# A change to a kernel

A Trainium2 kernel in Tile for eight cores. Each change is traced through the code before it is run; then its result is given, and at the end why.

## The inputs

From the reference program:

~~~python
D_MODEL = 1024
BATCH = 1
SEQ = 256
DEPTH = 2
GRID_W = 64
CTX_LEN = 256
N_EVEN = (DEPTH + 1) // 2
N_ODD = DEPTH // 2
EPS = 1e-6
CONV_CH = D_MODEL // 2
CONV_W = 3
NA_HEADS = 8
NA_HEAD_DIM = D_MODEL // 2 // NA_HEADS
NA_DIM = NA_HEADS * NA_HEAD_DIM
WIN_H = 8
WIN_W = 16
EVEN_IN = 3 * CONV_CH + 3 * NA_DIM
EVEN_OUT = CONV_CH + NA_DIM
RET_HEADS = 4
RET_QK_DIM = D_MODEL // RET_HEADS
RET_V_DIM = 2 * RET_QK_DIM
RET_CHUNK = 128
RET_QK = RET_HEADS * RET_QK_DIM
RET_V = RET_HEADS * RET_V_DIM
ODD_IN = 2 * RET_QK + 2 * RET_V
ROPE_BASE = 10000.0
N_GROUPS = 4
EXPERTS_PER_GROUP = 8
EXPERT_HIDDEN = D_MODEL // 4
TOP_K_IN_GROUP = 2
GROUP_HIDDEN = EXPERTS_PER_GROUP * EXPERT_HIDDEN
kernel_name = 'hybrid_dit_shortconv_natten_retnet_hmoe'
_drawn_inputs = setup_float32
def setup_float32(seed: int = 0) -> dict:
    key = jax.random.key(0)
    ks = jax.random.split(key, 24)
    f32 = jnp.float32
    D = D_MODEL
    def nrm(k, shape, s):
        return jax.random.normal(k, shape, f32) * s
    decay_base = -(5.0 + jnp.arange(RET_HEADS, dtype=f32)) * math.log(2.0)
    return {
        'x': nrm(ks[0], (BATCH, SEQ, D), 1.0),
        'c': nrm(ks[1], (BATCH, D), 1.0),
        'ctx': nrm(ks[2], (BATCH, CTX_LEN, D), 1.0),
        'c_ctx': nrm(ks[3], (D,), 1.0),
        'ada_w': nrm(ks[4], (DEPTH, D, 6 * D), 0.5 * D ** -0.5),
        'ada_b': nrm(ks[5], (DEPTH, 6 * D), 0.02),
        'norm1_g': 1.0 + nrm(ks[6], (DEPTH, D), 0.02),
        'norm2_g': 1.0 + nrm(ks[7], (DEPTH, D), 0.02),
        'w_in_e': nrm(ks[8], (N_EVEN, D, EVEN_IN), D ** -0.5),
        'conv_w': nrm(ks[9], (N_EVEN, CONV_W, CONV_CH), CONV_W ** -0.5),
        'na_rpb': nrm(ks[10], (N_EVEN, NA_HEADS, 2 * WIN_H - 1, 2 * WIN_W - 1), 0.1),
        'w_out_e': nrm(ks[11], (N_EVEN, EVEN_OUT, D), EVEN_OUT ** -0.5),
        'w_in_o': nrm(ks[12], (N_ODD, D, ODD_IN), D ** -0.5),
        'ret_decay_f': decay_base + nrm(ks[13], (N_ODD, RET_HEADS), 0.05),
        'ret_decay_b': decay_base + nrm(ks[14], (N_ODD, RET_HEADS), 0.05),
        'w_out_o': nrm(ks[15], (N_ODD, RET_V, D), RET_V ** -0.5),
        'router_gw': nrm(ks[16], (DEPTH, D, N_GROUPS), D ** -0.5),
        'router_gb': nrm(ks[17], (DEPTH, N_GROUPS), 0.01),
        'router_ew': nrm(ks[18], (DEPTH, D, N_GROUPS * EXPERTS_PER_GROUP), D ** -0.5),
        'router_eb': nrm(ks[19], (DEPTH, N_GROUPS * EXPERTS_PER_GROUP), 0.01),
        'moe_w1': nrm(ks[20], (DEPTH, N_GROUPS, D, GROUP_HIDDEN), D ** -0.5),
        'moe_w3': nrm(ks[21], (DEPTH, N_GROUPS, D, GROUP_HIDDEN), D ** -0.5),
        'moe_w2': nrm(ks[22], (DEPTH, N_GROUPS, GROUP_HIDDEN, D), EXPERT_HIDDEN ** -0.5),
        'final_g': 1.0 + nrm(ks[23], (D,), 0.02),
    }
def setup_float32(seed=0):
    import zlib
    import numpy as np
    out = dict(_drawn_inputs(seed))
    spreads = {}
    factors = {'norm1_g': 3.565,
     'norm2_g': 3.814,
     'na_rpb': 36.029,
     'router_gb': 27.945,
     'router_eb': 18.453,
     'final_g': 8.645}
    for name, (base, spread) in spreads.items():
        noise = np.random.default_rng([zlib.crc32(name.encode()), seed]).standard_normal(out[name].shape)
        drawn = base * np.exp(spread * noise) if base else spread * noise
        out[name] = jnp.asarray(drawn.astype(out[name].dtype))
    for name, factor in factors.items():
        out[name] = (out[name] * factor).astype(out[name].dtype)
    return out
def setup_inputs():
    return {k: jnp.asarray(v).astype(jnp.bfloat16) for k, v in setup_float32(0).items()}
~~~

## The kernel

This version passes the check below. Parts that the changes do not touch are left out, as marked.

~~~python
import contextlib
import numpy as np
import concourse.bass as bass
from concourse import mybir
F16 = mybir.dt.float16
BF = mybir.dt.bfloat16
F32 = mybir.dt.float32
I32 = mybir.dt.int32
ACT = mybir.ActivationFunctionType
OP = mybir.AluOpType
AX = mybir.AxisListType
GROUPS = [list(range(8))]
# ... lines 13 to 29 left out
def _consts():
# ... lines 31 to 72 left out
    off = {}
    cols = 0
    for n in order:
        off[n] = (cols, c[n].shape[1])
# ... lines 77 to 94 left out
    for row in range(34):
        bias = row >= 32
        hr = row - 32 if bias else row // 2 % 2
        sx = row % 2
        sel[row, 0] = (h == hr) & (((t >= 2) == (sx == 1)) | bias)
        for cc in range(2):
            sel[row, 1 + cc] = (q1 == 2 * hr + cc) & (sx == 0 or bias)
        sel[row, 3 + hr] = sx == 0 or bias
# ... lines 103 to 113 left out
    return arr, efb, off, f32, selr.reshape(34, 11 * 128).astype(np.float16)
def kernel(tc, ins, outs):
    nc = tc.nc
    arr, efb_np, off, f32arr, selr_np = _consts()
    d_c16 = nc.inline_tensor(arr, name="kc16")
# ... lines 119 to 121 left out
    SYNC = mybir.DependencyInfo(mybir.DependencyClass.Sync, mybir.DependencyReason.DATA)
    with (
        tc.sbuf_pool(name="wts", bufs=1) as wp,
# ... lines 125 to 127 left out
        tc.tile_pool(name="dr", bufs=1, space=bass.MemoryType.DRAM) as dp,
    ):
        def psum(shape, dt=F32):
            return pp.tile(shape, dt, name="ps", tag="ps")
        sp_pid = nc.sync.partition_id()
# ... lines 133 to 135 left out
        def load(out, in_, depth=3, after=None):
            d = nc.sync.dma_start(out=out, in_=in_)
            if depth and len(loads) >= depth:
                tc.add_manual_dep(d.ins, loads[-depth].ins.name, SYNC, reason="bounded prefetch")
            if after is not None:
                tc.add_manual_dep(d.ins, after.ins.name, SYNC, reason="behind the exchange")
            loads.append(d)
            return d
        c16 = wp.tile([128, arr.shape[1]], F16, name="c16")
        def K(n, lo=0, hi=None):
            o, w = off[n]
            return c16[:, o + lo : o + (w if hi is None else hi)]
# ... lines 148 to 151 left out
        region.enter_context(tc.manual_schedule(engines={ET.SP}))
        warmth = ap.tile([128, 1], F32, name="warmth")
        nc.vector.memset(warmth[:], 0.0)
        cvec = ap.tile([128, 2], BF, name="cvec")
        nc.sync.dma_start(out=cvec[:, 0:1], in_=ins["c"][0, :].rearrange("(p o) -> p o", o=1))
# ... lines 157 to 169 stand in the diff
        ada = wp.tile([128, 2, 6144], BF, name="ada", tag="A")
        adw = ins["ada_w"].rearrange("l p n -> p l n")
        load(ada[:, 0, 0:2048], adw[:, 0, 0:2048], depth=0)
        x_sb = ap.tile([128, 4, 1024], BF, name="x_sb", tag="X1")
        load(x_sb[:, 0:2], ins["x"][0].rearrange("(t p) d -> p t d", p=128), depth=0)
        nc.sync.dma_start(out=c16[:, 0:128], in_=d_c16[:, 0:128])
        bn = ap.tile([24, 128], BF, name="bn")
        nc.gpsimd.dma_start(out=bn[0:16], in_=ins["ada_b"][0, 0:2048].rearrange("(r p) -> r p", p=128))
        nc.gpsimd.dma_start(out=bn[16:24], in_=ins["norm1_g"][0].rearrange("(r p) -> r p", p=128))
        cw = ap.tile([128, 3], BF, name="cw")
        nc.vector.memset(cw[:], 0.0)
        nc.gpsimd.dma_start(out=cw[64:128], in_=ins["conv_w"][0].rearrange("j c -> c j"))
        wie = wp.tile([128, 8, 6, 64], BF, name="wie", tag="wie")
        wiev = ins["w_in_e"][0].rearrange("(k p) (s c) -> p k s c", p=128, s=6)
        def load_wie(dst, src, after=None):
            load(wie[:, :, dst, :], wiev[:, :, src, bass.ds(sp_pid * 64, 64)], depth=0, after=after)
# ... lines 186 to 189 left out
        def power(out, x, e, add=EPS):
            if add is not None:
                nc.vector.tensor_scalar(out=out, in0=x, scalar1=add, scalar2=None, op0=OP.add)
                x = out
            return nc.gpsimd.tensor_tensor(out, x, e[0 : out.shape[0], 0 : out.shape[1]], op=OP.pow)
        onesb = ap.tile([1, 128], BF, name="onesb")
        nc.vector.memset(onesb[:], 1.0)
        scv = ap.tile([128, 1], F32, name="scv")
        nc.vector.memset(scv[0:64], 0.125)
        nc.vector.memset(scv[64:128], 1.0)
        def warm0(n):
# ... lines 201 to 207 stand in the diff
        nc.vector.scalar_tensor_tensor(out=s2[:], in0=th_c[:], scalar=1.0, in1=cvec[:], op0=OP.add, op1=OP.mult)
        zs = ap.tile([128, 46], F16, name="zs")
        nc.vector.memset(zs[:], 0.0)
        nc.vector.tensor_scalar(out=zs[:, 22:24], in0=s2[:], scalar1=0.5, scalar2=None, op0=OP.mult)
# ... lines 212 to 224 stand in the diff
        nc.vector.tensor_copy(m0[:], p0[:].rearrange("p n s -> p (n s)"))
        m0a = ap.tile([128, 8, 32], F32, name="m0a")
# ... lines 227 to 233 stand in the diff
        nc.sync.dma_start(out=c16[:, 128:NA], in_=d_c16[:, 128:NA])
        bias0 = ap.tile([128, 2, 4, 64], BF, name="bias0", tag="qkr")
        for qt in range(2):
            for q2 in range(2):
                row = 7 - 2 * qt - q2
                src = rpb_d[row : row + 4, :]
                v = bass.AP(tensor=src.tensor, offset=src.offset, ap=[[1, 64], [128, 4], [1, 64]])
                nc.sync.dma_start(out=bias0[64 * q2 : 64 * q2 + 64, qt], in_=v)
        for i in range(2):
            load(ada[:, 0, 2048 + 2048 * i : 4096 + 2048 * i], adw[:, 0, 2048 + 2048 * i : 4096 + 2048 * i])
        woe = wp.tile([128, 1024], BF, name="woe")
        load(woe[0:64], ins["w_out_e"][0, bass.ds(sp_pid * 64 + 512, 64), :])
        load(woe[64:128], ins["w_out_e"][0, bass.ds(sp_pid * 64, 64), :])
        selr = ap.tile([34, 11, 128], F16, name="selr")
        c32 = wp.tile([128, 9, 128], F32, name="c32")
        ngr = ap.tile([8, 512], BF, name="ngr")
        rw = ap.tile([128, 2, 8, 36], BF, name="rw")
        rb = ap.tile([1, 2, 36], BF, name="rb")
        xo = ap.tile([128, 512], BF, name="xo")
        def small_loads(after):
            g = nc.gpsimd
            d = g.dma_start(out=selr[:].rearrange("p n f -> p (n f)"), in_=d_selr[:, :])
            tc.add_manual_dep(d.ins, after.ins.name, SYNC, reason="not urgent")
            with tc.issue_after(d.ins):
                for s, srct in enumerate((ins["x"], ins["ctx"])):
                    for h in range(2):
                        g.dma_start(
                            out=xo[64 * h + 32 * s : 64 * h + 32 * s + 32],
                            in_=srct[0].rearrange("(t p) d -> t p d", t=2)[:, bass.ds(pool_pid * 16, 16), 512 * h : 512 * h + 512],
                        )
                for n, src in enumerate((ins["norm2_g"][0], ins["norm1_g"][1], ins["norm2_g"][1], ins["final_g"][:])):
                    g.dma_start(out=ngr[2 * n : 2 * n + 2], in_=src.rearrange("(h f) -> h f", h=2))
        def small_loads2(after):
            g = nc.gpsimd
            d = g.dma_start(out=c32[:, 0:4].rearrange("p n f -> p (n f)"), in_=d_c32[:, 0:512])
            tc.add_manual_dep(d.ins, after.ins.name, SYNC, reason="not urgent")
            with tc.issue_after(d.ins):
                g.dma_start(
                    out=rw[:, :, :, 0:4].rearrange("p l k g -> p (l k) g"), in_=ins["router_gw"].rearrange("l (k p) g -> p (l k) g", p=128)
                )
# ... lines 274 to 279 stand in the diff
            g = nc.gpsimd
            d = g.dma_start(out=c16[:, NA:], in_=d_c16[:, NA:])
            tc.add_manual_dep(d.ins, after.ins.name, SYNC, reason="not urgent")
        def small_loads4(after):
            d = nc.gpsimd.dma_start(out=c32[:, 4:9].rearrange("p n f -> p (n f)"), in_=d_c32[:, 512:1152])
            tc.add_manual_dep(d.ins, after.ins.name, SYNC, reason="not urgent")
        w1, w3, w2 = {}, {}, {}
        def load_w13(l, hf, depth, after=None, which=(0, 1), half=(0, 1)):
            if l not in w1:
                w1[l] = wp.tile([128, 8, 1024], BF, name=f"w1_{l}", tag="w1")
                w3[l] = wp.tile([128, 8, 1024], BF, name=f"w3_{l}", tag="w3")
            cs = slice(512 * hf, 512 * hf + 512)
            for dst, src in [((w1[l], "moe_w1"), (w3[l], "moe_w3"))[i] for i in which]:
                v = ins[src][l, 0].rearrange("(k p) n -> p k n", p=128)
                for kh in half:
                    load(dst[:, 4 * kh : 4 * kh + 4, cs], v[:, 4 * kh : 4 * kh + 4, cs], depth, after)
        def load_w2(l, depth, after=None, which=range(4)):
            if l not in w2:
                w2[l] = wp.tile([128, 8, 1024], BF, name=f"w2_{l}", tag="w2")
            v = ins["moe_w2"][l, 0].rearrange("(k p) n -> p k n", p=128)
            for kh in which:
                load(w2[l][:, 2 * kh : 2 * kh + 2], v[:, 2 * kh : 2 * kh + 2], depth, after)
# ... lines 302 to 307 stand in the diff
                nc.scalar.activation(junk[:], x_sb[:, t], ACT.Square, scale=1.0 / 32, accum_out=ss0[:, t : t + 1])
            else:
                nc.vector.scalar_tensor_tensor(
                    out=junk[:], in0=x_sb[:, t], scalar=1.0 / 1024, in1=x_sb[:, t], op0=OP.mult, op1=OP.mult, accum_out=ss0[:, t : t + 1]
                )
        def rstd0(s):
            return power(rs0[:, 2 * s : 2 * s + 2], ss0[:, 2 * s : 2 * s + 2], mhalf)
        def diag(s):
            for t in (2 * s, 2 * s + 1):
# ... lines 317 to 323 stand in the diff
        bncol = ap.tile([128, 24], F32, name="bncol")
        nc.vector.tensor_copy(bncol[:], pbn[:])
        square(2)
        md = ap.tile([128, 2, 8, 2], F32, name="md")
        nc.vector.tensor_reduce(md[:].rearrange("p j k s -> p (j k s)"), m0a[:].rearrange("p r n -> p n r"), axis=AX.X, op=OP.add)
        nc.vector.tensor_tensor(
            md[:], md[:], bncol[:, 0:16].rearrange("p (j k) -> p j k", j=2).unsqueeze(3).to_broadcast([128, 2, 8, 2]), op=OP.add
        )
        nc.vector.scalar_tensor_tensor(
            out=md[:, 1], in0=md[:, 1], scalar=1.0,
            in1=bncol[:, 16:24].unsqueeze(2).to_broadcast([128, 8, 2]), op0=OP.add, op1=OP.mult,
# ... lines 335 to 352 left out
        def evac(s, k):
            o, i = hT[:, k, 256 * s : 256 * s + 256], pts[s][k // 2][:, k % 2]
            if k // 2 % 2 == 0:
                nc.vector.tensor_scalar(
                    out=o, in0=i, scalar1=md[:, 1, k, s : s + 1], scalar2=md[:, 0, k, s : s + 1], op0=OP.mult, op1=OP.add
# ... lines 358 to 362 left out
        rlast = rstd0(1)
# ... lines 364 to 368 left out
        warm0(2)
        project(0, 0)
        pts[1] = [psum([128, 2, 256]) for _ in range(4)]
        transpose_x(1)
        project(0, 1)
# ... lines 374 to 391 stand in the diff
        nc.vector.tensor_copy(kac, pg[1][:])
        project(1, 2)
        nc.scalar.copy(vax, pg[2][:])
        parts = {}
        def mod_matmuls(l, j0, j1, pm=None, part=None):
            n = 2 * (j1 - j0)
            if pm is None:
                pm = psum([2 * n, 512])
            for i in part or range(n):
                lo = 22 - 2 * i
                nc.tensor.matmul(
                    pm[:], lhsT=zs[:, lo : lo + 2 * n], rhs=ada[:, l, 1024 * j0 + 512 * i : 1024 * j0 + 512 * i + 512],
# ... lines 404 to 406 left out
        def mod_part(l, j0, j1, pm=None):
            n = 2 * (j1 - j0)
            if pm is None:
                pm = mod_matmuls(l, j0, j1)
            ms = ap.tile([2 * n, 512], F16, name=f"ms{l}{j0}", tag={(0, 2): "ms", (1, 0): "qkr", (1, 3): "at"}[l, j0])
            nc.scalar.copy(ms[:], pm[:])
            return ms
        def mod_tile(l, j0, j1, tag, after=None):
            n = 2 * (j1 - j0)
            p = ap.tile([34, j1 - j0, 512], F16, name=f"parts{l}{j0}", tag=tag)
            d = nc.gpsimd.dma_start(
                out=p[32:34], in_=ins["ada_b"][l, 1024 * j0 : 1024 * j1].rearrange("(j h f) -> h j f", h=2, f=512)
            )
            if after is not None:
                tc.add_manual_dep(d.ins, after.ins.name, SYNC, reason="behind the exchange")
# ... lines 422 to 442 left out
        for t in order:
# ... lines 444 to 447 left out
            if t < 2:
                nc.tensor.matmul(sc[t][:, 0:256], lhsT=K("flip"), rhs=biasm[:, t], start=False, stop=True)
        v_sb = ap.tile([128, 4, 64], F16, name="v_sb")
        pv = psum([128, 4, 64], F16)
        for t in range(4):
            nc.tensor.transpose(pv[:, t], vax[0:64, 128 * t : 128 * t + 128], K("ident")[0:64, 0:64])
        mod_matmuls(0, 2, 6, pm0, range(2, 8))
        for t in order:
            nk = 512 if t < 2 else 256
            nmx = tp.tile([128, 1], F32, name="nmx", bufs=4)
            nc.vector.tensor_reduce(nmx[:], sc[t][:, 0:nk], axis=AX.X, op=OP.max, negate=True)
            pe[t] = pes[t // 2][:, t % 2]
            ssum[t] = tp.tile([128, 1], F32, name="ssum", bufs=4)
# ... lines 461 to 467 stand in the diff
        def reduce_scatter(pieces):
            with tc.collective(replica_groups=GROUPS, shared_outs=[d for d, _ in pieces], sems=len(pieces)) as cc:
                incs = []
                for n, (dst, src) in enumerate(pieces):
                    incs.append(
                        cc.remote_dma_broadcast_einops(dst, src, remote_sem=cc.sems[n], rearrange="R (S a) n -> S (R a) n")
                    )
                trig = cc.last_trigger
                for n, (dst, _) in enumerate(pieces):
                    cc.wait_inc(cc.sems[n], incs[n], acquire=[dst])
            return trig
# ... lines 479 to 486 left out
        def normalize(t):
            nk = 512 if t < 2 else 256
            nc.vector.reciprocal(ssum[t][:], ssum[t][:])
            nc.vector.tensor_scalar(out=pe[t][:, 0:nk], in0=pe[t][:, 0:nk], scalar1=ssum[t][:], scalar2=None, op0=OP.mult)
        def transpose_p(t):
            k0 = 0 if t < 2 else 256
            pt = psum([128, 4, 128], F16)
            for kt in range(k0 // 128, 4):
                nc.tensor.transpose(pt[:, kt], pe[t][:, 128 * kt - k0 : 128 * kt - k0 + 128], K("ident"))
# ... lines 496 to 502 left out
        def mix_out(s):
            for t in (2 * s, 2 * s + 1):
                for hf in range(2):
                    pw = psum([128, 512])
                    nc.tensor.matmul(pw[:], lhsT=yT[:, 128 * t : 128 * t + 128], rhs=woe[:, 512 * hf : 512 * hf + 512], start=True, stop=True)
                    (nc.scalar.copy if hf else nc.vector.tensor_copy)(rsA[:, t, 512 * hf : 512 * hf + 512], pw[:])
        def gate_conv(s):
            nc.vector.tensor_tensor(yT[64:128, 256 * s : 256 * s + 256], pzc[64:128, s], qab[64:128, 256 * s : 256 * s + 256], op=OP.mult)
# ... lines 511 to 532 left out
        for i in range(3):
            load(ada[:, 1, 2048 * i : 2048 * i + 2048], adw[:, 1, 2048 * i : 2048 * i + 2048])
# ... lines 535 to 581 left out
        def warm(n):
            pm = psum([128, 512]) if n else None
            for _ in range(n):
                tc.keep_in_program_order(nc.tensor.matmul(pm[:], lhsT=K("ident"), rhs=c16[:, 0:512], start=True, stop=True))
        def own_sum(py, recv, tiles, NQ, sel=None, first=True, part=None, tmajor=False):
# ... lines 587 to 597 left out
        def residual(recv, tiles, g, xprev, nm):
            x = ap.tile([128, 512], F32, name=nm)
            sq = tp.tile([128, 2], F32, name="sq")
            pys = [psum([128, 256]) for _ in range(2)]
            for c in range(2):
                own_sum(pys[c], recv, tiles[0:2], 2, part=slice(256 * c, 256 * c + 256))
            for c in range(2):
                cs = slice(256 * c, 256 * c + 256)
                py = pys[c]
                own_sum(py, recv, tiles[2:4], 2, part=cs, first=False)
                t1 = tp.tile([128, 256], F32, name="t1", tag="f1")
                tc.keep_in_program_order(nc.vector.tensor_tensor(t1[:], py[:], g[:, cs], op=OP.mult))
                tc.keep_in_program_order(nc.vector.tensor_tensor(x[:, cs], t1[:], xprev[:, cs], op=OP.add))
                junk = tp.tile([128, 256], F16, name="junk3", tag="junk")
                nc.scalar.activation(junk[:], x[:, cs], ACT.Square, accum_out=sq[:, c : c + 1])
            return x, sq
        def shift_logits(l, shift, T, hTo=None):
            sb = ap.tile([16 * T, 36], F32, name=f"sb{l}", tag="sb")
            nc.scalar.copy(sb[:], router_logits(l, shift, T, True, hTo)[:])
# ... lines 617 to 622 left out
        def router_logits(l, h, T, bias, hTo=None):
            NT, NC_ = 16 * T, T
            if hTo is None:
                hTo = rows_T(h)
                warm(l)
# ... lines 628 to 632 left out
            if bias:
                nc.tensor.matmul(lg[:], lhsT=onesb[0:1, 0:NT], rhs=rb[:, l], start=False, stop=True)
# ... lines 635 to 637 left out
        def norm_mod(x, pair, gain, shift, out, sq=None, waiting=None, early=None, late=None, hot=0):
            W = x.shape[1]
            if sq is None:
                junk = tp.tile([128, W], F16, name="junk3", tag="junk")
                sq = tp.tile([128, 1], F32, name="sq1")
                nc.scalar.activation(junk[:], x[:], ACT.Square, accum_out=sq[:])
            n = sq.shape[1]
            if waiting is not None:
                waiting()
            pq = psum([128, 1])
            for i in range(n):
                nc.tensor.matmul(pq[:], lhsT=c32[:, pair], rhs=sq[:, i : i + 1], start=(i == 0), stop=(i == n - 1))
            rstd = tp.tile([128, 1], F32, name="rstd")
            if shift is not None or out is None:
                xg = tp.tile([128, W], F16, name="xg", tag="f2")
                nc.vector.tensor_tensor(xg[:], x[:], gain[:], op=OP.mult)
            pows.append(power(rstd[:], pq[:], mhalf))
            warm(hot)
            if early is not None:
                early(xg)
            if out is None:
                return xg, rstd
            if shift is None:
                nc.vector.scalar_tensor_tensor(out=out[:], in0=x[:], scalar=rstd[:], in1=gain[:], op0=OP.mult, op1=OP.mult)
            else:
                fixed(nc.vector.scalar_tensor_tensor(out=out[:], in0=xg[:], scalar=rstd[:], in1=shift[:], op0=OP.mult, op1=OP.add))
                if late is not None:
                    late(rstd)
        def gather_rows(dst, src):
            with tc.collective(replica_groups=GROUPS, shared_outs=[dst], sems=1) as cc:
                inc = cc.remote_dma_broadcast_einops(
                    dst, src, remote_sem=cc.sems[0], repeat="R (m a) f -> S (R a) (m f)", sizes={"a": 16}
                )
                trig = cc.last_trigger
                cc.wait_inc(cc.sems[0], inc, acquire=[dst])
            return trig
        def transposed(h):
            NC_ = h.shape[1] // 128
            pt = psum([128, NC_, 128], F16)
# ... lines 677 to 683 stand in the diff
            h = ap.tile([128, W], F16, name=f"h{l}", tag="hrow")
            lgp = []
            def scaled(rstd):
                lgs = tp.tile([NT, 36], F32, name="lgs", bufs=1)
                nc.vector.scalar_tensor_tensor(out=lgs[:], in0=lgp[0][:], scalar=rstd[0:NT], in1=rows[f"sb{l}"][:], op0=OP.mult, op1=OP.add)
                lgp.append(lgs)
            def route(gts):
# ... lines 691 to 697 left out
                nc.vector.tensor_scalar(out=pen[:], in0=gl, scalar1=ngm[:], scalar2=1e30, op0=OP.add, op1=OP.mult)
                nc.vector.tensor_tensor(
                    msk[:].rearrange("p (g e) -> p g e", g=4), el.rearrange("p (g e) -> p g e", g=4),
                    pen[:].unsqueeze(2).to_broadcast([NT, 4, 8]), op=OP.add,
                )
                nc.scalar.activation(ge[:], gl, ACT.Exp, bias=ngm[:], accum_out=gs[:])
                routing()
                nc.vector.max(top[:], msk[:])
                nc.vector.tensor_scalar(out=nm1[:], in0=top[:, 0:1], scalar1=-1.0, scalar2=None, op0=OP.mult)
                nc.scalar.activation(ex[:], msk[:], ACT.Exp, bias=nm1[:])
                nc.vector.tensor_scalar(out=rg[:], in0=gs[:], scalar1=2.0, scalar2=None, op0=OP.mult)
                nc.vector.reciprocal(rg[:], rg[:])
                nc.vector.scalar_tensor_tensor(
                    out=exs[:], in0=msk[:], scalar=top[:, 1:2], in1=ex[:], op0=OP.is_ge, op1=OP.mult, accum_out=den[:]
                )
                nc.vector.reciprocal(den[:], den[:])
                nc.vector.tensor_scalar(out=gts[:], in0=exs[:], scalar1=den[:], scalar2=rg[:], op0=OP.mult, op1=OP.mult)
            norm_mod(
                x, 0 if l == 0 else 1, gain, shift, h, sq, rows2_late if l else rows0_late,
                lambda xg: lgp.append(router_logits(l, xg, T, False)), scaled, hot=2 * l,
            )
            if mid is not None:
                mid()
            PW = W // NP
            hall = ap.tile([128, NP, NQ, T, PW], F16, name=f"hall{l}", tag="X1")
            gall = ap.tile([128, T, 32], F16, name=f"gall{l}")
            gts = tp.tile([NT, 32], F16, name="gts")
            with tc.collective(replica_groups=GROUPS, shared_outs=[hall[:, p] for p in range(NP)] + [gall[:]], sems=NP + 1) as cc:
# ... lines 726 to 732 left out
                trig = send(0)
                if after_hall is not None and NP == 1:
                    after_hall(trig)
                route(gts)
                inc1 = cc.remote_dma_broadcast_einops(
                    gall[:], gts[:], remote_sem=cc.sems[NP], repeat="R (t a) f -> S (R a) t f", sizes={"a": 16}
                )
                trig = cc.last_trigger
                if after_hall is not None and NP > 1:
                    after_hall(trig)
                for p in range(1, NP):
                    send(p)
                cc.wait_inc(cc.sems[NP], inc1, acquire=[gall[:]])
                for p in range(NP):
                    cc.wait_inc(cc.sems[p], incs[p], acquire=[hall[:, p]])
            if after_gates is not None:
                after_gates(trig)
            gm = ap.tile([128, T, 4], F16, name=f"gm{l}")
            gmx = tp.tile([128, T], F32, name="gmx")
            nc.vector.tensor_reduce(gmx[:], gall[:, :, bass.ds(dve_pid * 4, 4)], axis=AX.X, op=OP.max)
            sel = tp.tile([128, T], F16, name="sel")
            nsel = tp.tile([128, T], F32, name="nsel")
            nc.vector.tensor_scalar(out=sel[:], in0=gmx[:], scalar1=0.0, scalar2=None, op0=OP.is_gt)
            nc.vector.tensor_scalar(out=nsel[:], in0=gmx[:], scalar1=0.0, scalar2=4096.0, op0=OP.is_le, op1=OP.mult)
            pos = psum([128, T])
            nc.tensor.matmul(pos[:], lhsT=K("tri"), rhs=sel[:], start=True, stop=False)
            for t in range(T - 1):
                nc.tensor.matmul(
                    pos[:, t + 1 :], lhsT=ones16[:], rhs=sel[:, t : t + 1].to_broadcast([128, T - 1 - t]), start=False, stop=(t == T - 2)
# ... lines 762 to 768 left out
            def gathered(C, oh):
                hg = ap.tile([128, 8, C], F16, name="hg", tag="hg")
                c4 = 4 // NQ if NP > 1 else 0
                for k4 in range(2):
# ... lines 773 to 783 left out
                    if NP > 1:
                        dst, src = hg[:].rearrange("d (q p c) n -> d p q c n", q=NQ, p=NP)[:, k4], ph[:].rearrange("d (q c) n -> d q c n", q=NQ)
                    else:
                        dst, src = hg[:, 4 * k4 : 4 * k4 + 4], ph[:]
                    (nc.scalar.copy if k4 else nc.vector.tensor_copy)(dst, src)
                return hg
            def scattered(C, oh, tag):
                po = psum([128, T, 128], F16)
                for t in range(T):
                    nc.tensor.transpose(po[0:C, t], oh[:, t], K("ident"))
                ohT = ap.tile([128, T, 128], F16, name="ohT", tag=tag)
                nc.vector.tensor_copy(ohT[0:C], po[0:C])
                return ohT
            def second_more(C, hid, ohT):
                y = ap.tile([128, 1024], F16, name="y", tag="y")
                for hf in range(2):
                    py = psum([128, 512])
                    for m in range(8):
                        nc.tensor.matmul(
                            py[0:C], lhsT=hid[:, m], rhs=w2[l][:, m, 512 * hf : 512 * hf + 512], start=(m == 0), stop=(m == 7)
                        )
                    yo = y[0:C, 512 * hf : 512 * hf + 512]
                    if l:
                        nc.vector.tensor_tensor(yo, py[0:C], rows["g2f"][0:C, hf], op=OP.mult)
                    else:
                        (nc.scalar.copy if hf else nc.vector.tensor_copy)(yo, py[0:C])
                for t in range(T):
                    for hf in range(2):
                        psc = psum([128, 512])
                        nc.tensor.matmul(psc[:], lhsT=ohT[0:C, t], rhs=y[0:C, 512 * hf : 512 * hf + 512], start=True, stop=True)
                        dst = part[:, t, 512 * hf : 512 * hf + 512]
                        nc.vector.tensor_tensor(dst, psc[:], dst, op=OP.add)
            def second_main(hid, ohT):
                y = ap.tile([128, 1024], F16, name="y", tag="y")
                py = [psum([128, 256]) for _ in range(4)]
                def products(q, ms):
                    for m in ms:
                        nc.tensor.matmul(
                            py[q][0:C], lhsT=hid[:, m], rhs=w2[l][:, m, 256 * q : 256 * q + 256], start=(m == 0), stop=(m == 7)
                        )
                def take(q):
                    yo = y[0:C, 256 * q : 256 * q + 256]
                    if l:
                        nc.vector.tensor_tensor(yo, py[q][0:C], rows["g2f"][0:C, q // 2, 256 * (q % 2) : 256 * (q % 2) + 256], op=OP.mult)
                    else:
                        (nc.scalar.copy if q % 2 else nc.vector.tensor_copy)(yo, py[q][0:C])
                def scatter(q):
                    for t in range(0, T, 2):
                        psc = psum([128, 2, 256])
                        for tt in range(2):
                            nc.tensor.matmul(
                                psc[:, tt], lhsT=ohT[0:C, t + tt], rhs=y[0:C, 256 * q : 256 * q + 256], start=True, stop=True
                            )
                        act = (t == 2) if T == 4 else q < 3
# ... lines 838 to 846 left out
            def main_block():
                oh = tp.tile([128, T, C], F16, name="oh", tag="oh")
                for t in range(T):
                    nc.vector.tensor_scalar(
                        out=oh[:, t], in0=K("iota", 0, C), scalar1=posm[:, t : t + 1], scalar2=None, op0=OP.is_equal
                    )
                cnt = tp.tile([128, 1], F32, name="cnt")
                nc.vector.tensor_reduce(cnt[:], pcnt[:], axis=AX.X, op=OP.add)
                cnti = ap.tile([128, 1], I32, name=f"cnti{l}")
                nc.vector.tensor_copy(cnti[:], cnt[:])
                hg = gathered(C, oh)
                pgs = psum([4, C])
                for t in range(T):
                    nc.tensor.matmul(pgs[:], lhsT=gm[:, t], rhs=oh[:, t], start=(t == 0), stop=(t == T - 1))
                gs4 = tp.tile([4, C], F16, name="gs4", bufs=1)
                nc.vector.tensor_copy(gs4[:], pgs[:])
                ohT = scattered(C, oh, "ohT")
                pgt = psum([128, 4, C])
                for e in range(4):
# ... lines 866 to 871 stand in the diff
                    for w, p in ((w1[l], p1), (w3[l], p3)):
                        for mi in range(4):
                            m = 4 * g + mi
                            for k in range(8):
                                nc.tensor.matmul(
                                    p[:, mi], lhsT=w[:, k, 128 * m : 128 * m + 128], rhs=hg[:, k], start=(k == 0), stop=(k == 7)
                                )
                    th = tp.tile([128, 4, C], F32, name="th", tag="f1")
                    nc.scalar.activation(th[:], p1[:], ACT.Tanh, scale=0.5)
                    uu = tp.tile([128, 4, C], F32, name="uu", tag="f2")
                    nc.vector.scalar_tensor_tensor(out=uu[:], in0=th[:], scalar=1.0, in1=p1[:], op0=OP.add, op1=OP.mult)
                    vv = tp.tile([128, 2, 2, C], F32, name="vv", tag="f3")
                    nc.vector.tensor_tensor(
                        vv[:], p3[:].rearrange("p (e m) c -> p e m c", e=2),
                        gb[:, 2 * g : 2 * g + 2].unsqueeze(2).to_broadcast([128, 2, 2, C]), op=OP.mult,
                    )
                    nc.vector.tensor_tensor(hid[:, 4 * g : 4 * g + 4], uu[:], vv[:].rearrange("p e m c -> p (e m) c"), op=OP.mult)
                if before_second is not None:
                    before_second()
                second_main(hid, ohT)
                return cnti
            def more_block(base):
                oh = tp.tile([128, T, 128], F16, name="oh", tag="oh")
                for t in range(T):
                    nc.vector.tensor_scalar(
                        out=oh[:, t], in0=K("iota"), scalar1=base[:], scalar2=posm[:, t : t + 1], op0=OP.add, op1=OP.is_equal
                    )
                nc.vector.tensor_scalar(out=base[:], in0=base[:], scalar1=128.0, scalar2=None, op0=OP.add)
                hg = gathered(128, oh)
                pgt = psum([128, 4])
                for t in range(T):
                    nc.tensor.matmul(pgt[:], lhsT=oh[:, t], rhs=gm[:, t], start=(t == 0), stop=(t == T - 1))
# ... lines 904 to 906 left out
                for hf in range(2):
# ... lines 908 to 913 left out
                    nc.scalar.activation(th[:], p1[:], ACT.Tanh, scale=0.5)
                    uu = tp.tile([128, 512], F32, name="uu", tag="f2")
                    nc.vector.scalar_tensor_tensor(out=uu[:], in0=th[:], scalar=1.0, in1=p1[:], op0=OP.add, op1=OP.mult)
                    for e in range(2):
                        es = slice(256 * e, 256 * e + 256)
                        nc.vector.scalar_tensor_tensor(
                            out=hr[:, 512 * hf + 256 * e : 512 * hf + 256 * e + 256], in0=p3[:, es],
                            scalar=gt[:, 2 * hf + e : 2 * hf + e + 1], in1=uu[:, es], op0=OP.mult, op1=OP.mult,
# ... lines 922 to 924 left out
                for m in range(8):
                    nc.tensor.transpose(ph[:, m], hr[:, 128 * m : 128 * m + 128], K("ident"))
# ... lines 927 to 930 left out
            nc.gpsimd.memset(base[:], float(C))
            creg = nc.values_load(cnti[0:1, 0:1], min_val=0, max_val=128 * T)
            with tc.If(creg > C):
                with tc.For_i(C, creg, 128):
                    more_block(base)
            recv = ap.tile([128, T, 1024], F16, name=f"recv{l}", tag="V")
            trig = reduce_scatter([(flat(recv[:]), flat(part[:]))])
            return recv, trig
        sh2r = plain_row(0, 3, "sh2r")
        gn2 = gain_row(0, 4, 0, "gn2")
        g1r = plain_row(0, 2, "g1r")
        warm(4)
        shT = rows_T(sh2r, True)
        region.close()
        x1, sq1 = residual(rdA, ((2, False), (3, False), (0, False), (1, True)), g1r, xo, "x1")
        rows = {}
        ms1 = {}
        def rows0_late():
            rows["g2r"] = plain_row(0, 5, "g2r")
            rows["sb0"] = shift_logits(0, sh2r, 4, shT)
            warm(3)
        def rows2_late():
            rows["fin"] = norm_row(3, ap)
            warm(1)
        def while_routing1():
            rows["g2f"] = rows_full(5, "g2f", "g2f")
            warm(11)
        def while_routing0():
            ms1[0] = mod_matmuls(1, 0, 3)
            ms1[3] = mod_matmuls(1, 3, 6)
# ... lines 961 to 966 stand in the diff
            for sx in range(2):
                dtmp = tp.tile([128, 2, 256], F32, name="dtmp", tag="f3")
                dm = dmat[:, 2 * sx : 2 * sx + 2]
                nc.scalar.activation(dtmp[:], efv[:, 0, sx], ACT.Exp, scale=lgd[:, 0:1])
                nc.scalar.activation(dm, efv[:, 1, sx], ACT.Exp, scale=lgd[:, 1:2])
                nc.gpsimd.tensor_tensor(dm, dm, dtmp[:], op=OP.add if sx else OP.mult)
            for jt in range(2):
                d = dmat[:, jt, 128 * jt : 128 * jt + 128]
                nc.gpsimd.tensor_tensor(d, d, K("ident"), op=OP.add)
# ... lines 976 to 981 left out
        def after_gates0(trig):
            mod_gather1(trig)
            load_w2(0, 3, trig)
            big = wp.tile([128, 12288], BF, name="big", tag="A")
            L1["wio"] = wio = big[:, 0:8192].rearrange("p (k s c) -> p k s c", k=8, s=4)
            L1["woo"] = woo = big[:, 8192:10240].rearrange("p (k n) -> p k n", k=2)
            L1["efb"] = efb = big[:, 10240:12288].bitcast(F16)
            wiov = ins["w_in_o"][0].rearrange("(k p) n -> p k n", p=128)
            load(efb, d_efb[:, :], 3)
# ... lines 991 to 997 stand in the diff
        small_loads3(trig)
        sh1b = plain_row(1, 0, "sh1r")
        gn1b = gain_row(1, 1, 1, "gn1")
        sh2b = plain_row(1, 3, "sh2q", "q")
        gn2b = gain_row(1, 4, 2, "gn2q", "q")
        warm(4)
        shT = rows_T(sh2b, True)
        warm(2)
        rows["sb1"] = shift_logits(1, sh2b, 2, shT)
        wio, woo, dmat = L1["wio"], L1["woo"], L1["dmat"]
        warm(2)
        x2, sq2 = residual(recv, ((0, False), (1, False), (2, False), (3, True)), rows["g2r"], x1, "x2")
        xg1, rstd1 = norm_mod(x2, 0, gn1b, None, None, sq2, lambda: warm(3), hot=6)
        dg1 = ap.tile([128, 128], F16, name="dg1")
        nc.vector.tensor_scalar(out=dg1[:], in0=K("ident"), scalar1=rstd1[:], scalar2=None, op0=OP.mult)
        pt = psum([128, 4, 128])
        for c in range(4):
            cs = slice(128 * c, 128 * c + 128)
            nc.tensor.matmul(pt[:, c], lhsT=sh1b[:, cs], rhs=K("ident"), start=True, stop=False)
# ... lines 1017 to 1023 left out
        with tc.collective(replica_groups=GROUPS, shared_outs=[hTx, hTc], sems=2) as cc:
            for n, (dst, src) in enumerate(((hTx, h1o[0]), (hTc, h1o[1]))):
                inc = cc.remote_dma_broadcast_einops(
                    dst, src[:].rearrange("p t a k -> p (t a k)"), remote_sem=cc.sems[n], repeat="R p f -> S p R f"
                )
            trig = cc.last_trigger
# ... lines 1030 to 1032 left out
        warm(7)
        wog = woo.bitcast(F16)
        for k in range(2):
            for hf in range(2):
                cs = slice(512 * hf, 512 * hf + 512)
                nc.vector.tensor_tensor(wog[:, k, cs], woo[:, k, cs], g1f[:, hf], op=OP.mult)
# ... lines 1039 to 1041 left out
        small_loads4(trig)
# ... lines 1043 to 1049 left out
        qkr = ap.tile([128, 2, 2, 256], F16, name="qkr", tag="qkr")
# ... lines 1051 to 1059 left out
        def rope(dt):
            psw = psum([128, 2, 256])
            nc.tensor.matmul(psw[:].rearrange("p s n -> p (s n)"), lhsT=K("swap"), rhs=qk[:, dt], start=True, stop=True)
            ra = tp.tile([128, 2, 256], F32, name="ra", tag="f1")
            rb_ = tp.tile([128, 2, 256], F32, name="rb_", tag="f2")
            cosv = K("cos", 256 * dt, 256 * dt + 256).unsqueeze(1).to_broadcast([128, 2, 256])
            sinv = K("sin", 256 * dt, 256 * dt + 256).unsqueeze(1).to_broadcast([128, 2, 256])
            nc.vector.tensor_tensor(ra[:], qk[:, dt].rearrange("p (s n) -> p s n", s=2), cosv, op=OP.mult)
            nc.vector.tensor_tensor(rb_[:], psw[:], sinv, op=OP.mult)
            nc.vector.tensor_tensor(qkr[:, dt], ra[:], rb_[:], op=OP.add)
# ... lines 1070 to 1174 left out
        recv, _ = moe(1, 2, px, None, gn2b, sh2b, 96, 1, None, lambda: nc.scalar.copy(x3[:], px3[:]), while_routing1)
# ... lines 1176 to 1179 left out
        own_sum(px, recv, ((0, False), (1, True)), 4, first=False, tmajor=True)
# ... lines 1181 to 1198 left out
~~~

## The check

Each version is built for the chip and then run in the instruction-level simulator with its race detector on. The run must end, and the outputs must be finite and agree with the reference within bounds. A version can fail by a data race, a semaphore race, a deadlock, NaN or inf, wrong values, a read of memory that it has not written, or a refusal by the build. The simulator fills memory that was never written with NaN and refuses most reads of bytes that still belong to an earlier tile. Tile gives a tile its slot at its first write; tiles of one tag take their slots in the order in which the code first writes them, while other ready work may be reordered; a deadlock over slots is found when the kernel is built.

## Change 1, to the kernel above

~~~diff
--- before.py
+++ after.py
@@ -157,13 +157,11 @@
         nc.sync.dma_start(out=cvec[:, 1:2], in_=ins["c_ctx"][:].rearrange("(p o) -> p o", o=1))
         rpb_s = ap.tile([15, 128], BF, name="rpb_s")
         nc.vector.memset(rpb_s[:], 0.0)
-        nc.scalar.dma_start(out=rpb_s[:, 48:79], in_=ins["na_rpb"][0, 0])
+        nc.gpsimd.dma_start(out=rpb_s[:, 48:79], in_=ins["na_rpb"][0, 0])
         dec = ap.tile([1, 2], BF, name="dec")
-        nc.scalar.dma_start(out=dec[:, 0:1], in_=ins["ret_decay_f"][0:1, 0:1])
-        nc.scalar.dma_start(out=dec[:, 1:2], in_=ins["ret_decay_b"][0:1, 0:1])
         rpb_d = dp.tile([15, 128], BF, name="rpb_d")
         u = ap.tile([128, 2, 258], F16, name="u", tag="u2")
-        nc.gpsimd.memset(u[:], 0.0)
+        nc.vector.memset(u[:], 0.0)
         ones16 = ap.tile([128, 128], F16, name="ones16")
         nc.vector.memset(ones16[:], 1.0)
         nc.scalar.activation(warmth[:], warmth[:], ACT.Tanh)
@@ -201,7 +199,7 @@
             pm = psum([128, 512])
             for _ in range(n):
                 nc.tensor.matmul(pm[:], lhsT=ones16[:], rhs=u[:].rearrange("p s n -> p (s n)")[:, 0:512], start=True, stop=True)
-        warm0(8)
+        warm0(7)
         th_c = ap.tile([128, 2], F32, name="th_c")
         nc.scalar.activation(th_c[:], cvec[:], ACT.Tanh, scale=0.5)
         s2 = ap.tile([128, 2], F32, name="s2")
@@ -212,13 +210,6 @@
         p0 = psum([128, 16, 2])
         for n in range(16):
             p0_last = nc.tensor.matmul(p0[:, n], lhsT=ada[:, 0, 128 * n : 128 * n + 128], rhs=zs[:, 22:24], start=True, stop=True)
-        pdec = psum([128, 2])
-        nc.tensor.matmul(pdec[:], lhsT=onesb[:], rhs=dec[:], start=True, stop=True)
-        lgd = ap.tile([128, 2], F32, name="lgd")
-        nc.scalar.activation(lgd[:], pdec[:], ACT.Exp)
-        nc.vector.tensor_scalar(out=lgd[:], in0=lgd[:], scalar1=-1.0, scalar2=1.0, op0=OP.mult, op1=OP.add)
-        nc.scalar.activation(lgd[:], lgd[:], ACT.Ln)
-        nc.scalar.activation(warmth[:], warmth[:], ACT.Exp)
         warm0(5)
         load(x_sb[:, 2:4], ins["ctx"][0].rearrange("(t p) d -> p t d", p=128), depth=0, after=p0_last)
         m0 = ap.tile([128, 32], F32, name="m0")
@@ -227,7 +218,6 @@
         with tc.collective(replica_groups=GROUPS, shared_outs=[m0a[:]], sems=1) as cc:
             inc = cc.remote_dma_broadcast_einops(m0a[:], m0[:], remote_sem=cc.sems[0], repeat="R p f -> S p R f")
             cc.wait_inc(cc.sems[0], inc, acquire=[m0a[:]])
-        nc.gpsimd.dma_start(out=rpb_d[:, :], in_=rpb_s[:])
         for dst, src in ((0, 3), (1, 0), (2, 4), (3, 1), (4, 5), (5, 2)):
             load_wie(dst, src)
         NA = off["swap"][0]
@@ -274,6 +264,8 @@
                 g.dma_start(
                     out=rw[:, :, :, 4:36].rearrange("p l k g -> p (l k) g"), in_=ins["router_ew"].rearrange("l (k p) g -> p (l k) g", p=128)
                 )
+                g.dma_start(out=dec[:, 0:1], in_=ins["ret_decay_f"][0:1, 0:1])
+                g.dma_start(out=dec[:, 1:2], in_=ins["ret_decay_b"][0:1, 0:1])
                 g.dma_start(out=rb[:, :, 0:4], in_=ins["router_gb"][:, :].unsqueeze(0))
                 g.dma_start(out=rb[:, :, 4:36], in_=ins["router_eb"][:, :].unsqueeze(0))
         def small_loads3(after):
@@ -302,6 +294,9 @@
         ss0 = ap.tile([128, 4], F32, name="ss0")
         rs0 = ap.tile([128, 4], F32, name="rs0")
         dg = ap.tile([128, 4, 128], F16, name="dg")
+        def after_pool(first, op):
+            tc.add_manual_dep(op.ins, first.ins.name, SYNC, reason="not urgent")
+            return op
         def square(t):
             junk = tp.tile([128, 1024], F16, name="junk")
             if t % 2 == 0:
@@ -317,7 +312,8 @@
                 nc.vector.tensor_scalar(out=dg[:, t], in0=K("ident"), scalar1=rs0[:, t : t + 1], scalar2=None, op0=OP.mult)
         square(0)
         square(1)
-        rstd0(0)
+        rfirst = rstd0(0)
+        after_pool(rfirst, nc.gpsimd.dma_start(out=rpb_d[:, :], in_=rpb_s[:]))
         pbn = psum([128, 24])
         nc.tensor.matmul(pbn[:], lhsT=bn[:], rhs=K("ident")[0:24, 0:24], start=True, stop=True)
         warm0(7)
@@ -374,18 +370,19 @@
         for k in (0, 2, 1, 3, 4, 6, 5, 7):
             evac(1, k)
         project(0, 2)
-        small_loads(rlast)
-        small_loads2(rlast)
         dcw = ap.tile([128, 3, 128], F16, name="dcw")
-        nc.gpsimd.tensor_tensor(
+        dcwi = nc.gpsimd.tensor_tensor(
             dcw[:], K("ident").unsqueeze(1).to_broadcast([128, 3, 128]), cw[:].unsqueeze(2).to_broadcast([128, 3, 128]), op=OP.mult
         )
+        after_pool(rlast, dcwi)
         qka = ap.tile([128, 2, 512], F16, name="qka", tag="at")
         vyt = ap.tile([128, 2, 512], F16, name="vyt", tag="v1")
         qab, kac, vax, yT = qka[:, 0], qka[:, 1], vyt[:, 0], vyt[:, 1]
         biasm = ap.tile([128, 2, 256], F16, name="biasm", tag="sg")
         for qt in range(2):
-            nc.gpsimd.tensor_tensor(biasm[:, qt], bias0[:, qt].rearrange("p r c -> p (r c)"), K("nmask"), op=OP.add)
+            blast = after_pool(rlast, nc.gpsimd.tensor_tensor(biasm[:, qt], bias0[:, qt].rearrange("p r c -> p (r c)"), K("nmask"), op=OP.add))
+        small_loads(blast)
+        small_loads2(blast)
         project(1, 0)
         nc.scalar.activation(qab, pg[0][:], ACT.Copy, scale=scv[:])
         project(1, 1)
@@ -461,7 +458,7 @@
             nc.scalar.activation(pe[t][:, 0:nk], sc[t][:, 0:nk], ACT.Exp, bias=nmx[:], accum_out=ssum[t][:])
             if t == 3:
                 nc.scalar.copy(v_sb[:], pv[:])
-        nc.gpsimd.tensor_tensor(
+        nc.vector.tensor_tensor(
             u[64:128, :, 1:257], kac[64:128].rearrange("p (s n) -> p s n", s=2), vax[64:128].rearrange("p (s n) -> p s n", s=2), op=OP.mult
         )
         parts02, n02 = mod_tile(0, 2, 6, "X3")
@@ -677,7 +674,7 @@
             for c in range(NC_):
                 nc.tensor.transpose(pt[:, c], h[:, 128 * c : 128 * c + 128], K("ident"))
             return pt
-        def moe(l, T, x, sq, gain, shift, C, NP, after_gates=None, mid=None, routing=lambda: warm(9), after_hall=None, before_second=None):
+        def moe(l, T, x, sq, gain, shift, C, NP, after_gates=None, mid=None, routing=lambda: warm(9), after_hall=None, before_second=None, during_first=None):
             NT, NQ = 16 * T, 8 // T
             W = 1024 // NQ
             NC_ = W // 128
@@ -866,6 +863,8 @@
                     nc.tensor.matmul(pgt[:, e], lhsT=K("ident", e, e + 1)[0:4].to_broadcast([4, 128]), rhs=gs4[:], start=True, stop=True)
                 gb = ap.tile([128, 4, C], F16, name="gb", tag="gb")
                 nc.scalar.copy(gb[:], pgt[:])
+                if during_first is not None:
+                    during_first()
                 hid = ap.tile([128, 8, C], F16, name="hid", tag="hid")
                 for g in range(2):
                     p1, p3 = psum([128, 4, C]), psum([128, 4, C])
@@ -961,6 +960,14 @@
             warm(3)
         def after_hall0(trig):
             load_w13(0, 1, 3, trig)
+        lgd = ap.tile([128, 2], F32, name="lgd")
+        def rates():
+            pdec = psum([128, 2])
+            nc.tensor.matmul(pdec[:], lhsT=onesb[:], rhs=dec[:], start=True, stop=True)
+            nc.scalar.activation(lgd[:], pdec[:], ACT.Exp)
+            nc.vector.tensor_scalar(out=lgd[:], in0=lgd[:], scalar1=-1.0, scalar2=1.0, op0=OP.mult, op1=OP.add)
+            nc.scalar.activation(lgd[:], lgd[:], ACT.Ln)
+            nc.scalar.activation(warmth[:], warmth[:], ACT.Tanh)
         def decays():
             L1["dmat"] = dmat = ap.tile([128, 4, 256], F32, name="dmat", tag="P4")
             efv = L1["efb"].rearrange("p (d s j i) -> p d s j i", d=2, s=2, j=2)
@@ -991,7 +998,7 @@
             hp = sp_pid // 2
             for sct, o in enumerate((hp * 256, hp * 256 + 1024, sp_pid * 256 + 2048, sp_pid * 256 + 4096)):
                 load(wio[:, :, sct, :], wiov[:, :, bass.ds(o, 256)], 3)
-        recv, trig = moe(0, 4, x1, sq1, gn2, sh2r, 128, 2, after_gates0, None, while_routing0, after_hall0, decays)
+        recv, trig = moe(0, 4, x1, sq1, gn2, sh2r, 128, 2, after_gates0, None, while_routing0, after_hall0, decays, rates)
         load_w13(1, 0, 3, evacs[-1], (0,))
         load_w13(1, 0, 3, None, (1,), (0,))
         load(L1["woo"], ins["w_out_o"][0].rearrange("(k p) n -> p k n", p=128), 3)
~~~

### Trace

1. The diff, hunk by hunk.
- Lines 157-169: the `na_rpb` load into `rpb_s[:, 48:79]` moves from the ACT queue to the Pool queue. The two `dec` loads leave. `u` is zeroed by VectorE instead of GpSimd.
- Line 204: `warm0(8)` becomes `warm0(7)`.
- Lines 215-221: the `pdec` matmul, the `lgd` chain and one `warmth` Exp leave.
- Line 230: the DMA `rpb_d <- rpb_s` leaves.
- `small_loads2`: gains the two `dec` loads on Pool.
- Lines 302-307: a helper `after_pool(first, op)` that adds a Sync edge.
- Line 320: `rfirst = rstd0(0)`, then the `rpb_d` DMA behind it.
- Lines 377-388: `dcw` and `biasm` operations get edges from `rlast`. `small_loads` and `small_loads2` now follow `blast`.
- Line 464: the gated product into `u` moves from GpSimd to VectorE.
- `moe`: new parameter `during_first`, called after `gb` is copied.
- Before `decays`: `lgd` and `rates()`. The layer 0 `moe` call passes `rates`.

2. `rpb_s` load. `nc.vector.memset(rpb_s[:], 0.0)` precedes the DMA in the text, and Tile orders the overlapping writes. The tile and the source are both bf16 in the listed inputs, so no cast arises. A GpSimd queue may carry a plain DMA. Closed.

3. `u`. The memset is F16 in SBUF, legal on VectorE. `warm0` reads `u[:]` flattened, columns 0 to 511 of 516. The memset is traced before `warm0(7)`, so those bytes are written under that name. One fewer matmul in `warm0` changes no data, since `pm` there has no printed reader. Closed.

4. The removed `lgd` block. Does anything use `lgd` between its old place and its new one? The printed readers are in `decays`: `scale=lgd[:, 0:1]` and `scale=lgd[:, 1:2]`. `decays` is passed as `before_second`, called after the loop over `g`. `rates` is passed as `during_first`, called before `hid` is allocated and before that loop. In the one call with `rates`, the order is therefore `lgd` written, then `lgd` read. Positional order: `while_routing0` is `routing`, `after_hall0` is `after_hall`, `decays` is `before_second`, `rates` is `during_first`. Closed.

5. Contents of `rates`. `onesb` is [1,128] and `dec` [1,2], both bf16, giving `pdec` [128,2]; the matmul has `start=True`. The ACT Exp reads PSUM and writes SBUF. VectorE then forms 1 minus it, and ACT takes Ln. With decays from near -5·ln 2 to near -8·ln 2 the Ln argument is between about 0.97 and 1, finite. The closing Tanh on `warmth` acts on zeros that earlier Tanh left at 0. The bank comes from tag `ps`; the pool's `bufs` line is left out. The evacuation of `pdec` by the first Exp waits only for its matmul, so its slot is returned without needing a later one. No cycle is visible in the printed code.

6. `dec`. Its writes are now inside `small_loads2`, called after `blast`, at the point where `project(1, 0)` follows. `rates` is traced far later, so the dependency from DMA to matmul exists. Closed.

7. The `rpb_d` move. Who reads `rpb_d`, and where in the text? The reader is printed right after `NA = off["swap"][0]` and the `c16[:, 128:NA]` load:
`src = rpb_d[row : row + 4, :]`
`v = bass.AP(tensor=src.tensor, offset=src.offset, ap=[[1, 64], [128, 4], [1, 64]])`
`nc.sync.dma_start(out=bias0[64 * q2 : 64 * q2 + 64, qt], in_=v)`
The loop stands at the body's level, not inside a function, so it is traced where it is written. First trip: qt=0, q2=0, row 7, so rows 7 to 10. Second: row 6, rows 6 to 9. Third: row 5. Last: qt=1, q2=1, row 4, rows 4 to 7.

8. Where is the write now? Before, `nc.gpsimd.dma_start(out=rpb_d[:, :], in_=rpb_s[:])` stood just before the `load_wie` loop, thus ahead of those four reads. After, it is
`after_pool(rfirst, nc.gpsimd.dma_start(out=rpb_d[:, :], in_=rpb_s[:]))`
following `square(0)`, `square(1)` and `rstd0(0)`, all past the definitions of `small_loads` to `load_w2` and past the `bias0` loop. Neither hunk moves the loop.

9. Could another write of `rpb_d` supply the bytes? The tile is created by `dp.tile([15, 128], BF, name="rpb_d")`; the only printed writer is the DMA of step 8. The lines left out between, 186-189 and the like, are unchanged by the diff, and the base needed only the removed DMA. Nothing printed fills it earlier.

10. Could Tile reverse the pair? Dependencies follow the trace: at the time of the four reads there is no writer of `rpb_d`, so no read-after-write edge exists. When the write comes it is a write after a read, so it must wait for those reads. The new edge from `rfirst` only delays the write further. The SP queue is under `tc.manual_schedule(engines={ET.SP})`, which does not bring a later Pool DMA ahead of it. So the reads take DRAM bytes that were never written. This suspicion does not close: it is a read of unwritten memory, on every schedule.

11. Consequence if the read itself were let through: `bias0` would hold NaN fill, `biasm` adds it to `nmask`, and the matmul `rhs=biasm[:, t]` carries it into `sc[t]` for t < 2. NaN would then be a later sign of the same read.

12. `after_pool` edges. `add_manual_dep(op, first)` makes `op` wait for `first`, in the same argument order as `load` uses. `rfirst` is the `pow` returned by `power`. `rlast = rstd0(1)` is traced before `dcwi` and `biasm`. `blast` holds the second `biasm` operation. `small_loads(blast)` thus waits for work that depends on earlier loads; `blast` itself needs `bias0` and `nmask`, neither loaded by `small_loads`. No cycle there.

13. The product into `u`: VectorE with `kac[64:128]` and `vax[64:128]`, output `u[64:128, :, 1:257]`. Both SBUF inputs start at partition 64, the same quadrant, so the Trainium skill's hang condition for VectorE, two SBUF inputs starting in different quadrants, does not arise. Both tiles are written by the copies after `project(1, 1)` and `project(1, 2)`. Closed.

14. Weighing. The only fault found is the write of `rpb_d` placed after its four reads; it holds on every schedule and comes early. The forecast is a failure by reading DRAM memory that was never written. NaN in an output ranks second, should the read be tolerated, and a slot complaint or deadlock from the build ranks third.

Verdict before the run: it reads memory that it has not written, or goes out of bounds (chance of passing: 4 in 100).

### Result

The version produced NaN or inf.

~~~text
concourse.bass_interp.WorkerFailure: Worker process crashed during simulation: 1 (exit code 1), 2 (exit code 1), 3 (exit code 1), 4 (exit code 1), 5 (exit code 1), 6 (exit code 1), 7 (exit code 1), 8 (exit code 1)
Worker 1 raised bass_rust.NonfiniteError: rpb_d_128 has 16384 nan elements, 100%
(The other workers' errors are in this exception's `raised`, and on stderr.)
~~~

## Trying a fix

Steps 7 to 10 found this fault. Worker 1's message names `rpb_d_128` with 16384 nan elements, 100%: that count is 64 x 4 x 64, the whole view `v` of one `bias0` load. The loads must follow the write; moving them keeps that DMA behind `rfirst`.

~~~diff
--- before.py
+++ after.py
@@ -224,10 +224,4 @@
         nc.sync.dma_start(out=c16[:, 128:NA], in_=d_c16[:, 128:NA])
         bias0 = ap.tile([128, 2, 4, 64], BF, name="bias0", tag="qkr")
-        for qt in range(2):
-            for q2 in range(2):
-                row = 7 - 2 * qt - q2
-                src = rpb_d[row : row + 4, :]
-                v = bass.AP(tensor=src.tensor, offset=src.offset, ap=[[1, 64], [128, 4], [1, 64]])
-                nc.sync.dma_start(out=bias0[64 * q2 : 64 * q2 + 64, qt], in_=v)
         for i in range(2):
             load(ada[:, 0, 2048 + 2048 * i : 4096 + 2048 * i], adw[:, 0, 2048 + 2048 * i : 4096 + 2048 * i])
@@ -315,4 +309,10 @@
         rfirst = rstd0(0)
         after_pool(rfirst, nc.gpsimd.dma_start(out=rpb_d[:, :], in_=rpb_s[:]))
+        for qt in range(2):
+            for q2 in range(2):
+                row = 7 - 2 * qt - q2
+                src = rpb_d[row : row + 4, :]
+                v = bass.AP(tensor=src.tensor, offset=src.offset, ap=[[1, 64], [128, 4], [1, 64]])
+                nc.sync.dma_start(out=bias0[64 * q2 : 64 * q2 + 64, qt], in_=v)
         pbn = psum([128, 24])
         nc.tensor.matmul(pbn[:], lhsT=bn[:], rhs=K("ident")[0:24, 0:24], start=True, stop=True)
~~~

The four reads are now traced after the only printed write of `rpb_d`, so each waits for it. `bias0` is still written before `biasm` reads it. The SP queue waits there for `rfirst`, which needs only `ss0` and the `x` rows loaded earlier, so no cycle appears. Slots do not grow, and the later tiles of tag `qkr` stay later. What remains is a second fault in left-out lines, such as another SP load that depends on the old order. Chance of passing: 88 in 100.

The patched version passed the check.

The run confirms that the moved loop cures the fault, though the patched version was not run on a chip. No run tested the other hunks alone. The forecast's "needs only `ss0` and the `x` rows" leaves out `mhalf`, the third argument of `power` in `rstd0`. The `bias0` loads give up their earlier place on the SP queue. Moving the write back before the loop would also mend it, but undo part of the change.

## Why change 1 failed

Tile draws dependencies in the order of the code: a read placed ahead of the first write has no writer to wait for, and the write must wait for the read. Before the change, the write of `rpb_d` stood ahead of the `bias0` loop, and that order alone protected the four loads.

A chip would be harmed too: the code shows the loads taking whatever bytes `rpb_d`'s memory held, and `bias0` reaches the scores through `biasm`. Not run on a chip.

The trace in hindsight. Steps 7 to 10 decided it, and their finding holds. Step 11 is conditional, and its condition was not met: the message names the scratch tile itself, so the NaN was met at the read and never reached `sc[t]`. Step 14 and the verdict found the cause but missed the kind of result: they put a read of unwritten memory first and "NaN in an output" second, while the run ended as NaN, reported on the scratch tile and not on an output. The program was built and simulated, so the slot complaint that step 14 ranks third did not come. Step 5 left the pool's depth open, and steps 5, 6, 12 and 13 found no second fault; the patched version keeps those edits and passes the check.

To carry over. When a change moves the write of a DRAM scratch tile later in the code, find every read of that tile and check that each still follows the write, because Tile takes dependencies in code order and a read placed first waits for nothing.
